# A change to a kernel

A Trainium2 kernel in raw Bass. Each change is traced through the code before it is run; then its result is given, and at the end why.

## The inputs

From the reference program:

~~~python
D_MODEL = 2048
BATCH = 1
SEQ = 256
DEPTH = 1
RET_HEADS = 8
RET_QK_DIM = 128
RET_V_DIM = 256
RET_QK_WIDTH = RET_HEADS * RET_QK_DIM
RET_V_WIDTH = RET_HEADS * RET_V_DIM
RET_CHUNK = 128
ROPE_BASE = 10000.0
S5_GROUP = 16
S5_WIDTH = D_MODEL // 2
S5_GROUPS = S5_WIDTH // S5_GROUP
S5_STATE = 64
DT_MIN = 1e-3
DT_MAX = 1e-1
D_FF = -(-8 * D_MODEL // (3 * 256)) * 256
NORM_EPS = 1e-6
GN_EPS = 1e-5
IN_SIZES = (RET_QK_WIDTH, RET_QK_WIDTH, RET_V_WIDTH, RET_V_WIDTH, S5_WIDTH, D_MODEL, D_MODEL)
IN_WIDTH = sum(IN_SIZES)
IN_SPLITS = tuple(int(s) for s in np.cumsum(IN_SIZES)[:-1])
BRANCH_WIDTH = D_MODEL // 2
N_BRANCH = 3
ATTN_HEAD_DIM = 128
ATTN_HEADS = BRANCH_WIDTH // ATTN_HEAD_DIM
ATTN_WIDTH = ATTN_HEADS * ATTN_HEAD_DIM
MOBA_BLOCK = 256
MOBA_TOPK = 3
QUERY_CHUNK = 64
GLA_HEADS = 4
GLA_VAL_DIM = BRANCH_WIDTH // GLA_HEADS
GLA_KEY_DIM = GLA_VAL_DIM // 2
GLA_KEY_WIDTH = GLA_HEADS * GLA_KEY_DIM
GLA_VAL_WIDTH = GLA_HEADS * GLA_VAL_DIM
CONV_K = 3
def setup_inputs(seed=0):
    out = dict(first_inputs(seed))
    for name, value in second_inputs(seed + 1).items():
        if name != "x":
            out[name + "_2"] = value
    return out
def setup_inputs(seed=0):
    import zlib
    import numpy as np
    out = dict(_drawn_inputs(seed))
    spreads = {}
    factors = {'ssm_a_re': 64.0,
     'norm1_w_2': 3.236,
     'gla_b_2': 8.0,
     'gla_norm_w_2': 40.344,
     'norm2_w_2': 16.528,
     'final_norm_w_2': 8.537}
    for name, (base, spread) in spreads.items():
        noise = np.random.default_rng([zlib.crc32(name.encode()), seed]).standard_normal(out[name].shape)
        drawn = base * np.exp(spread * noise) if base else spread * noise
        out[name] = __import__('jax').numpy.asarray(drawn.astype(out[name].dtype))
    for name, factor in factors.items():
        out[name] = (out[name] * factor).astype(out[name].dtype)
    return out
~~~

## The kernel

This version passes the check below. Parts that the changes do not touch are left out, as marked.

~~~python
from contextlib import ExitStack
import concourse.bass as bass
from concourse import mybir
F32 = mybir.dt.float32
F32R = mybir.dt.float32r
I32 = mybir.dt.int32
ALU = mybir.AluOpType
ACT = mybir.ActivationFunctionType
AX_X = mybir.AxisListType.X
P = 128
T = 256
D = 2048
# ... lines 13 to 35 left out
class Phase:
    def __init__(self, iters, blocks, outs, summed=False, beside=1):
        self.iters, self.blocks, self.outs, self.summed, self.beside = iters, blocks, outs, summed, beside
        self.opens = False
        self.tiles = [n for kind, n in blocks if kind == W]
        self.asides = len(blocks) - len(self.tiles)
        assert len(self.tiles) % SLOTS == 0 and outs % 2 == 0
        self.offsets = [sum(n for _, n in blocks[:j]) * P * P for j in range(len(blocks))]
        self.words = sum(n for _, n in blocks) * P * P
    def uses(self, g, m):
        return g * (len(self.tiles) // SLOTS) + (self.first_block // SLOTS + m // SLOTS + 1)
    def weight_count(self, g, m):
        return g * len(self.tiles) + (self.first_weight + m + 1)
    def out_count(self, g, o):
        return g * self.outs + (self.first_out + o + 1)
# ... lines 51 to 55 left out
    def tiles_of(self, m):
        return self.tiles[m] if m < len(self.tiles) else KT
def schedule():
    w = (W, KT)
    a = (ADA, KT)
    ph = {
        "ada": Phase(8, [w] * 4, 0, summed=True),
        "u": Phase(2, [w] * 4 + [a] * 2, 4, beside=2),
        "heads": Phase(4, [w, w, w, a, w, w, a, w, w, w, a, w, w, a, w, w, a], 12),
        "ret": Phase(4, [w] * 8, 8),
        "glu": Phase(4, [w, w, a] * 4, 12, beside=2),
# ... lines 67 to 80 left out
        ph[name].opens = True
    block = weight = out = 0
    aside = [0, 0]
    for p in ph.values():
        p.first_block, p.first_weight, p.first_out, p.first_aside = block, weight, out, list(aside)
# ... lines 86 to 91 left out
def one(n):
    return bass.ds(n, 1)
class Own:
    def __init__(self, eng, sem):
        self.eng, self.sem, self.base, self.per, self.g, self.k, self.shift = eng, sem, 0, 0, 0, 0, 0
# ... lines 97 to 103 left out
    def mark(self, ins):
        ins.then_inc(self.sem, 1)
        self.k += 1
        return self.g * self.per + (self.base + self.k - self.shift)
    def step(self, ins):
        self.eng.wait_ge(self.sem, self.mark(ins))
# ... lines 110 to 113 left out
def program(nc, dram, out):
    ph = schedule()
    with ExitStack() as ctx:
        def sb(stack, name, shape, dt=F32):
            return stack.enter_context(nc.sbuf_tensor(name, shape, dt))
        def sem(name):
            return ctx.enter_context(nc.semaphore(name))
        raw, hi, lo = [], [], []
        for s in range(SLOTS):
            with ExitStack() as shared:
                raw.append(sb(shared, f"ring_raw{s}", [P, KT, P]))
            lo.append(sb(ctx, f"ring_lo{s}", [P, KT, P], F32R))
            hi.append(sb(ctx, f"ring_hi{s}", [P, KT, P], F32R))
# ... lines 127 to 133 left out
        gain = sb(ctx, "gain", [P, 4, KT])
# ... lines 135 to 253 left out
                    go_rstd = sb(early, "go_rstd", [P, T])
                    att_q = [sb(early, f"att_q{i}", [P, T]) for i in range(2)]
                    att_k = [sb(early, f"att_k{i}", [P, T]) for i in range(2)]
                    att_v = [sb(early, f"att_v{i}", [P, T]) for i in range(2)]
                with ExitStack() as late:
                    mixed = sb(late, "mixed_split", [P, KT, 2 * T], F32R)
                    with ExitStack() as conv:
                        cb = sb(conv, "conv_b", [P, T])
                        cc = sb(conv, "conv_c", [P, T])
                        cu = sb(conv, "conv_u", [P, T])
                        cp = sb(conv, "conv_p", [P, T + 2])
                        cy = sb(conv, "conv_y", [P, T])
                    mg = [sb(late, f"mg{i}", [P, T]) for i in range(2)]
                    br = [sb(late, f"br{i}", [P, T]) for i in range(3)]
                    y_out = sb(late, "y_out", [P, T])
            with ExitStack() as ffn:
                f2 = sb(ffn, "ffn2_split", [P, FF, 2 * T], F32R)
                f2_a = [sb(ffn, f"ffn2_a{i}", [P, T]) for i in range(2)]
                f2_b = [sb(ffn, f"ffn2_b{i}", [P, T]) for i in range(2)]
                f2_t = [sb(ffn, f"ffn2_t{i}", [P, T]) for i in range(2)]
                y_down = sb(ffn, "y_down", [P, T])
        def bank(name):
            return ctx.enter_context(nc.psum_tensor(name, [P, 2 * T], F32))
        acc = [bank("acc0"), bank("acc1")]
        p_turn, p_score, p_o, p_norm, p_z, p_y = (bank(n) for n in ("p_turn", "p_score", "p_o", "p_norm", "p_z", "p_y"))
        raw_in = [sem(f"raw_in{s}") for s in range(SLOTS)]
        slot_free = [sem(f"slot_free{s}") for s in range(SLOTS)]
        hi_done, lo_done = sem("hi_done"), sem("lo_done")
        half_done, evac_done = sem("half_done"), sem("evac_done")
        c_in, x_in, bias_in, start_in, late_in = (sem(n) for n in ("c_in", "x_in", "bias_in", "start_in", "late_in"))
        ones_set, part_done = sem("ones_set"), sem("part_done")
        c_tanh, c_done = sem("c_tanh"), sem("c_done")
        sq_done, sums_done, std_done = sem("sq_done"), sem("sums_done"), sem("std_done")
        sq_used = sem("sq_used")
        n_done, n_hi, h_done = sem("n_done"), sem("n_hi"), sem("h_done")
        dve_own, act_own, pool_own = sem("dve_own"), sem("act_own"), sem("pool_own")
        s5_trig, s5_params = sem("s5_trig"), sem("s5_params")
        s5_b_in = [sem(f"s5_b_in{i}") for i in range(2)]
        s5_c_in = [sem(f"s5_c_in{i}") for i in range(2)]
        z_done, x_half, x_ready = sem("z_done"), sem("x_half"), sem("x_ready")
        scan_core, scan_done, y_part = sem("scan_core"), sem("scan_done"), sem("y_part")
        s5_y_done, s5_sq, s5_in, s5_tanh, s5_m, s5_hi, s5_done = (
            sem(n) for n in ("s5_y_done", "s5_sq", "s5_in", "s5_tanh", "s5_m", "s5_hi", "s5_done"))
        R = {n: sem("ret_" + n) for n in ("rope", "decay", "turned", "scored", "v_n", "masked", "summed", "o", "mean",
                                          "dev", "sq", "var", "std", "tanh", "out", "hi", "done")}
        A = {n: sem("att_" + n) for n in ("turned", "scored", "v_n", "max", "exp", "p", "p_turned", "p_t", "summed",
                                          "hi", "done")}
        B = {n: sem("gla_" + n) for n in ("qk", "turned", "scored", "v_n", "intra", "kv", "s1", "states", "summed", "o",
                                          "var", "std", "tanh", "out", "hi", "done")}
        B0 = {n: sem("gate_" + n) for n in ("hi", "lo", "down", "half", "ad", "z", "zb", "abs", "ln", "log", "cum", "decays", "norm", "zero")}
        gr_tanh, gs_tanh, gb_tanh, mm_done, mm_hi, mm_split = (
            sem(n) for n in ("gr_tanh", "gs_tanh", "gb_tanh", "mm_done", "mm_hi", "mm_split"))
        m_done = sem("m_done")
        f_tanh, f_done, f_hi, f_split = sem("f_tanh"), sem("f_done"), sem("f_hi"), sem("f_split")
        cv_done, cv_hi, cv_split = sem("cv_done"), sem("cv_hi"), sem("cv_split")
        t0_done, mt_done, mx_done, mx_hi, mx_split = (sem(n) for n in ("t0_done", "mt_done", "mx_done", "mx_hi", "mx_split"))
        y_done = sem("y_done")
        out_ready, out_sent = sem("out_ready"), sem("out_sent")
        aside_in, aside_free = [[sem(f"aside_{n}{k}") for k in range(2)] for n in ("in", "free")]
        aside = {"u": [aside_y, aside_r], "heads": [aside_y], "glu": [aside_u, aside_s], "out1": [aside_u, aside_s], "ffa": aside_f}
        BY_POOL = {"glu": (0, 1), "out1": (1,), "ffa": (1,)}
        aside_mul, mod_done = [sem("aside_mul0"), sem("aside_mul1")], sem("mod_done")
        aside_after = {"glu": (s5_done, HALF), "ffa": (y_done, KT)}
        BY_PE = (0, 2, 4)
        block = ctx.enter_context(nc.Block())
        def opening(g):
            return isinstance(g, int) and g == 0
        def bodies(eng, p, first=0, last=0):
            for g in range(first):
                yield g
            if p.iters - last == first + 1:
                yield first
            elif p.iters - last > first:
                with eng.Fori(first, p.iters - last) as g:
                    yield g
            for g in range(p.iters - last, p.iters):
                yield g
        S5_Z = [0, 2, 4, 6]
        S5_Y = [4, 6, 8, 10]
        S5_FIRST = {"heads": 0, "ret": 4}
        S5_TAIL = [m - len(ph["ret"].tiles) for m in S5_Y if m >= len(ph["ret"].tiles)]
        def s5_due(name, g, m, lead=0):
            n = len(ph[name].tiles)
            due = []
            for i, at in enumerate(S5_Y):
                back = (at - lead) // n
# ... lines 340 to 346 stand in the diff
            before = {"glu": (0, 0), "out1": (0, 8), "ffa": (0, 12)}[name]
            return ph[name].asides_in(i % 2) * g + (before[i % 2] + i // 2 + 1)
        @block.sync
        def _(sp):
            sp.dma_start(c_act[:], dram["c_rows"]).then_inc(c_in, 16)
            for name, p in ph.items():
                for g in bodies(sp, p, first=name in ("ada", "glu")):
                    m = i = 0
                    for at in GLU_OPENING if name == "glu" and opening(g) else range(len(p.blocks)):
                        (kind, n), offset = p.blocks[at], p.offsets[at]
                        src = dram["w_" + name][g, offset:offset + n * P * P].rearrange("(p c) -> p c", p=P)
                        if kind == W:
                            if not (p.summed and isinstance(g, int)):
                                sp.wait_ge(slot_free[m % SLOTS], p.uses(g, m) - 1)
                            sp.dma_start(raw[m % SLOTS][:, 0:n, :].rearrange("p k c -> p (k c)"),
                                         src).then_inc(raw_in[m % SLOTS], 16)
                            m += 1
                        else:
                            count = p.aside_count(g, i)
                            if name in aside_after:
                                sp.wait_ge(*aside_after[name])
                            k = i % p.beside
                            if not isinstance(count, int) or count > 1:
                                sp.wait_ge(aside_free[k], count - 1)
                            sp.dma_start(aside[name][k][:], src).then_inc(aside_in[k], 16)
                            i += 1
            for kt in range(0, KT, 2):
                sp.wait_ge(out_ready, kt + 2)
                sp.dma_start(out[kt:kt + 2].rearrange("k p t -> p k t"), x[:, kt:kt + 2, :]).then_inc(out_sent, 16)
            sp.wait_ge(out_sent, 16 * KT // 2)
        @block.tensor
        def _(pe):
            mm = nc.tensor.matmul
            def product(p, g, o, pieces):
                count = p.out_count(g, o)
                dst = acc[o % 2]
                if not isinstance(count, int) or count > 2:
                    pe.wait_ge(evac_done, count - 2)
                for i, (m, t0, n, moving, k0) in enumerate(pieces):
                    whole, s = p.tiles_of(m), m % SLOTS
                    if t0 == 0:
                        pe.wait_ge(lo_done, p.weight_count(g, m))
                    for t in range(n):
                        end = i == len(pieces) - 1 and t == n - 1
                        mm(dst[:], hi[s][:, t0 + t, :], moving[:, k0 + t, :], start=i == 0 and t == 0, stop=False,
                           skip_group_check=True)
                        ins = mm(dst[:, T:], lo[s][:, t0 + t, :], moving[:, k0 + t, 0:T], start=False, stop=end,
                                 skip_group_check=True)
                    if t0 + n == whole:
                        ins.then_inc(slot_free[s], 1)
                    elif i == len(pieces) - 1:
                        ins.then_inc(part_done, 1)
            def opening_pair(p, ready):
                pe.wait_ge(lo_done, p.weight_count(0, 1))
                if p.first_out:
                    pe.wait_ge(evac_done, p.first_out)
                for t in range(KT):
                    pe.wait_ge(h_done, ready + t + 1)
                    for o in range(2):
                        mm(acc[o][:], hi[o][:, t, :], h[:, t, :], start=t == 0, stop=False, skip_group_check=True)
                        ins = mm(acc[o][:, T:], lo[o][:, t, :], h[:, t, 0:T], start=False, stop=t == KT - 1,
                                 skip_group_check=True)
                        if t == KT - 1:
                            ins.then_inc(slot_free[o], 1)
            def add_squares(stage):
                if stage:
                    pe.wait_ge(std_done, stage)
                for kt in range(KT):
                    pe.wait_ge(sq_done, KT * stage + kt + 1)
                    mm(p_norm[:, 0:T], ones[:], tile[kt % 2][:], start=kt == 0, stop=kt == KT - 1).then_inc(sq_used, 1)
            def add_features(stage):
                pe.wait_ge(sq_used, KT * (stage + 1))
                mm(p_norm[:, 0:T], ones[:], sq_sum[:], start=True, stop=True).then_inc(sums_done, 1)
            def s5_steps(name, g, m, tail=False):
                base = 4 * S5_FIRST[name]
                for i, tile in s5_due(name, g, m):
                    ut = g + tile // 4
                    pe.wait_ge(s5_c_in[i % 2], 32 * g + 16 * (tile // 2 + 1))
                    pe.wait_ge(scan_done, 4 * g + (tile + 1))
                    if i == 0 and not (isinstance(ut, int) and ut == 0):
                        pe.wait_ge(s5_y_done, ut)
                    for c in range(2):
# ... lines 429 to 553 left out
            def gate_down():
                pe.wait_ge(B0["lo"], 1)
# ... lines 556 to 653 left out
        def _(act):
# ... lines 655 to 657 left out
            def split_hi(p, g, m):
                n, s = p.tiles_of(m), m % SLOTS
                act.wait_ge(raw_in[s], p.uses(g, m) * 16)
                run(hi[s][:, 0:n, :], raw[s][:, 0:n, :], COPY).then_inc(hi_done, 1)
# ... lines 662 to 671 left out
            def ahead(p, g, m, end=False):
                if not (end and m + 2 >= len(p.tiles) or p.opens and opening(g) and m < 2):
                    split_hi(p, g, m + 2)
            def evacuated(p, g, o):
                act.wait_ge(evac_done, p.out_count(g, o))
            def ada_aside(name, g, i, tile):
# ... lines 678 to 682 left out
                run(mod[:, one(tile)], ada_sum[:, 5:6], ACT.Identity, bias=b_ada[:, one(tile)], scale=0.5).then_inc(mod_done, 1)
# ... lines 684 to 699 left out
            def split_h(stage, shift=None):
                with act.Fori(0, KT // 8) as q:
                    for b in range(8):
# ... lines 703 to 706 left out
                        else:
                            ins = run(h[:, k, 0:T], normed[:, k, T:], ACT.Identity, bias=mod[:, one(8 * q + (shift + b))])
# ... lines 709 to 769 left out
            def ret_step(r, g, i, n):
# ... lines 771 to 784 left out
                elif r == 5:
                    act.wait_ge(R["out"], n)
                    run(ret[:, 2 * g + i - 1, :, 0:T], o_t[:], COPY, scale=0.5).then_inc(R["hi"], 1)
            start()
            p = ph["u"]
            for g in range(p.iters):
                for m in range(4):
                    ahead(p, g, m)
# ... lines 793 to 795 left out
            for g in bodies(act, p, first=1):
                own.enter(4, g, first=1)
                for m in range(12):
                    i, r = divmod(m, 6)
                    ahead(p, g, m)
# ... lines 801 to 804 left out
                    if r == 3:
# ... lines 806 to 808 left out
                        run(scores[:, 0:T], lag[:], ACT.Exp, scale=log_g[:, one(n)])
                        run(scores[:, T:], lag[:, 0:P], ACT.Exp, scale=log_g[:, one(n)]).then_inc(R["decay"], 1)
# ... lines 811 to 814 left out
            for g in bodies(act, p, first=1, last=1):
                own.enter(4, g, first=1)
                for m in range(8):
                    ahead(p, g, m)
# ... lines 819 to 826 left out
                    if opening(g) and m < 3:
                        ret_step((1, 2, 4)[m], ph["heads"].iters, 0, HEADS)
                    s5_steps("ret", g, m, early=False)
                own.leave(1 if isinstance(g, int) else p.iters - 2)
            def gate_s(p, g, o, i):
                evacuated(p, g, o)
                tile_gate = gate[:, 4 * g + i, 0:T]
                run(tile_gate, tile_gate, ACT.Tanh, scale=0.5).then_inc(gs_tanh, 1)
            def glu_halves(p, g, o, m, i):
                half_out(p, g, o, m, part=4 * g + (i + 1))
                half_out(p, g, o + 1, m)
                evacuated(p, g, o + 1)
                run(val_b[:], val_b[:], ACT.Tanh, scale=0.5).then_inc(gb_tanh, 1)
            def merged_hi(g, i):
                act.wait_ge(mm_done, 4 * g + (i + 1))
                run(merged[:, 4 * g + i, 0:T], val_a[:], COPY, scale=0.5).then_inc(mm_hi, 1)
            p = ph["glu"]
            for g in bodies(act, p, first=1):
                if opening(g):
                    for m in range(4):
                        ahead(p, g, m)
                        half_out(p, g, m, m)
                        gate_s(p, g, m, m)
                        if m in S5_TAIL:
                            s5_steps("ret", ph["ret"].iters, m, early=False, tail=True)
# ... lines 852 to 859 stand in the diff
                    for i in range(4):
                        if i == 0:
                            ahead(p, g, 0)
                        half_out(p, g, 3 * i, 2 * i)
                        ahead(p, g, 2 * i + 1)
                        gate_s(p, g, 3 * i, i)
                        ada_aside("glu", g, i, 4 * g + (3 * KT + 8 + i))
                        glu_halves(p, g, 3 * i + 1, 2 * i + 1, i)
                        if i < 3:
                            ahead(p, g, 2 * i + 2)
                        merged_hi(g, i)
            def down(p, stage, y, blocks, updates=None):
                for g in bodies(act, p, last=updates == 3):
                    end = updates == 3 and isinstance(g, int)
                    for m in range(4 * blocks):
                        ahead(p, g, m, end)
                        if m % blocks == blocks - 1:
                            o = m // blocks
                            half_out(p, g, o, m)
                            if p.asides and o == 1:
                                ada_aside("out1", g, 1, 2 * g + (4 * KT + 9))
                            if updates is None:
                                evacuated(p, g, o)
                            else:
                                act.wait_ge(y_done, 4 * g + (16 * updates + o + 1))
                            square_of(stage, y[:, 4 * g + o, :], 4 * g + o, o % 2)
            def ffn(p, pair0, dst, first, a, t):
                for g in bodies(act, p, first=p.opens):
                    for i in range(4):
                        ahead(p, g, 2 * i)
                        half_out(p, g, 2 * i, 2 * i)
                        ahead(p, g, 2 * i + 1)
# ... lines 892 to 919 left out
            run(wa_hi[:], wa_raw[:], COPY).then_inc(B0["hi"], 1)
# ... lines 921 to 940 left out
            def att_step(r, g, i, n):
# ... lines 942 to 952 left out
                else:
                    act.wait_ge(A["summed"], n)
                    run(o_att[:, 4 * g + i - 1, 0:T], p_o[:, 0:T], COPY).then_inc(A["hi"], 1)
            p = ph["att"]
            for g in bodies(act, p, first=1):
                for m in range(12):
                    i, r = divmod(m, 3)
                    ahead(p, g, m)
# ... lines 961 to 967 left out
            def gla_step(r, g, i, n):
# ... lines 969 to 986 left out
                elif r == 5:
# ... lines 988 to 990 left out
                    ins.then_inc(B["hi"], 1)
            p = ph["gla"]
            for g in bodies(act, p, first=1):
                for m in range(12):
                    i, r = divmod(m, 6)
                    ahead(p, g, m)
# ... lines 997 to 1002 left out
            for g in bodies(act, p, first=1):
                for m in range(12):
                    ahead(p, g, m)
# ... lines 1006 to 1012 left out
            for g in bodies(act, p):
                for m in range(4):
                    ahead(p, g, m)
# ... lines 1016 to 1019 left out
            for g in bodies(act, p):
                for i in range(2):
                    ahead(p, g, 4 * i)
                    half_out(p, g, 5 * i, 4 * i)
                    ahead(p, g, 4 * i + 1)
                    evacuated(p, g, 5 * i)
                    run(mg[0][:], mg[0][:], ACT.Tanh, scale=0.5)
                    half_out(p, g, 5 * i + 1, 4 * i + 1)
                    ahead(p, g, 4 * i + 2)
                    evacuated(p, g, 5 * i + 1)
                    run(mg[1][:], mg[1][:], ACT.Tanh, scale=0.5).then_inc(mt_done, 1)
                    half_out(p, g, 5 * i + 2, 4 * i + 2, part=2 * g + (KT + i + 1))
                    half_out(p, g, 5 * i + 3, 4 * i + 2)
                    ahead(p, g, 4 * i + 3)
                    half_out(p, g, 5 * i + 4, 4 * i + 3)
                    act.wait_ge(mx_done, 2 * g + (i + 1))
                    run(mixed[:, 2 * g + i, 0:T], br[0][:], COPY, scale=0.5).then_inc(mx_hi, 1)
            down(ph["out2"], 5, x, 1, updates=2)
            std_of(5)
            split_hi(ph["ff2"], 0, 2)
            split_h(3)
            split_hi(ph["ff2"], 0, 3)
            ffn(ph["ff2"], FF, f2, 0, f2_a, f2_t)
            down(ph["down2"], 6, x, 3, updates=3)
            std_of(6)
        @block.vector
        def _(dve):
            v = nc.vector
            own = Own(dve, dve_own)
            tt, stt = v.tensor_tensor, v.scalar_tensor_tensor
            MUL, ADD, SUB = ALU.mult, ALU.add, ALU.subtract
            def split_lo(p, g, m):
                n, s = p.tiles_of(m), m % SLOTS
                dve.wait_ge(hi_done, p.weight_count(g, m))
                tt(lo[s][:, 0:n, :], raw[s][:, 0:n, :], hi[s][:, 0:n, :], SUB).then_inc(lo_done, 1)
            def ahead(p, g, m, end=False):
                if not (end and m + 2 >= len(p.tiles) or p.opens and opening(g) and m < 2):
                    split_lo(p, g, m + 2)
            def evac(p, g, o, dst, own_use=False):
                count = p.out_count(g, o)
                dve.wait_ge(half_done, count)
                tt(dst, acc[o % 2][:, 0:T], half[o % 2][:], ADD).then_inc(evac_done, 1)
                if own_use:
                    dve.wait_ge(evac_done, count)
            def ada(weights, landed, done, count, i, tile):
                dve.wait_ge(landed, 16 * count)
                v.tensor_tensor_reduce(weights, weights, c_act[:], 1.0, 0.0, MUL, ADD, ada_sum[:, i:i + 1]).then_inc(done, 1)
                dve.wait_ge(done, count)
                own.step(stt(mod[:, one(tile)], ada_sum[:, i:i + 1], 0.5, b_ada[:, one(tile)], MUL, ADD))
            def ada_aside(name, g, i, tile):
                k = i % ph[name].beside
                ada(aside[name][k][:], aside_in[k], aside_free[k], ph[name].aside_count(g, i), i, tile)
            def one_plus(i, n, t0):
                own.step(stt(gain[:, i, :], mod[:, t0:t0 + KT], 1.0, gains[:, n, :], ADD, MUL))
            def gated(i, n, t0):
                own.step(tt(gain[:, i, :], mod[:, t0:t0 + KT], gains[:, n, :], MUL))
            def inverse_std(stds):
# ... lines 1077 to 1083 stand in the diff
                    dve.wait_ge(n_hi, k + (16 * stage + 1))
                    if shift is None:
                        ins = tt(h[:, k, T:], normed[:, k, T:], h[:, k, 0:T], SUB)
                    else:
                        ins = stt(h[:, k, T:], normed[:, k, T:], mod[:, one(shift_at)], h[:, k, 0:T], ADD, SUB)
                    ins.then_inc(h_done, 1)
                LEAD, STEP = 2, 7
                for k in range(LEAD):
                    scaled(k)
                with dve.Fori(0, (KT - LEAD) // STEP) as q:
                    for b in range(STEP):
                        scaled(STEP * q + (b + LEAD))
                        split(STEP * q + b, STEP * q + ((shift or 0) + b))
                for k in range(KT - LEAD, KT):
                    split(k, (shift or 0) + k)
            def residual(y, i, stds):
                inverse_std(stds)
                with dve.Fori(0, KT // 4) as q:
                    own.enter(4, q)
                    marks = []
                    for b in range(4):
                        k = 4 * q + b
                        marks.append(own.mark(stt(y[:, k, :], y[:, k, :], gain[:, i, one(k)], rstd[:], MUL, MUL)))
                    for b in range(4):
                        k = 4 * q + b
# ... lines 1109 to 1116 left out
                t = [s5_t[:, n, :] for n in range(12)]
                tt(t[1], s5_a[:, 0, :], t[0], MUL)
                own.step(tt(t[2], s5_a[:, 1, :], t[0], MUL))
                half_op(t[5], t[2], 1.0 / TURN, MUL)
                half_op(t[5], t[5], ROUND, ADD)
                half_op(t[5], t[5], -ROUND, ADD)
                own.step(stt(t[3], t[5], -TURN_HI, t[2], MUL, ADD))
                own.step(stt(t[3], t[5], -TURN_LO, t[3], MUL, ADD))
                tt(t[6], s5_a[:, 0, :], s5_a[:, 0, :], MUL)
                own.step(tt(t[7], s5_a[:, 1, :], s5_a[:, 1, :], MUL))
                own.step(tt(t[6], t[6], t[7], ADD))
                v.reciprocal(t[6], t[6])
                v.tensor_scalar(t[3], t[3], PI_IN, -PI_IN, ALU.min, ALU.max).then_inc(s5_params, 1)
            v.memset(ones[:], 1.0).then_inc(ones_set, 1)
            v.memset(eps[:, 0:1], NORM_EPS)
            v.memset(eps[:, 1:2], GN_EPS).then_inc(ones_set, 1)
            dve.wait_ge(c_tanh, 1)
            own.step(stt(c_act[:], c_tanh_half[:], 1.0, c_act[:], ADD, MUL))
            dve.wait_ge(bias_in, 16)
            p = ph["ada"]
            for g in bodies(dve, p, first=1):
                own.enter(4, g, first=1)
                for j in range(4):
                    ada(raw[j][:].rearrange("p k c -> p (k c)"), raw_in[j], slot_free[j], p.uses(g, j), j, 4 * g + j)
                own.leave(1 if isinstance(g, int) else p.iters - 1)
# ... lines 1142 to 1150 stand in the diff
            for g in range(p.iters):
                for o in range(4):
                    ahead(p, g, o)
                    if o >= 2:
                        ada_aside("u", g, o - 2, 2 * g + (2 * KT + o - 2))
                    evac(p, g, o, u[:, 4 * g + o, :])
            def carry_on(xs, now, to, frm):
                re, neg_im = xs[:, 0, :], xs[:, 1, :]
                stt(re[:, to], re[:, frm], now[:, 0:1], re[:, to], MUL, ADD)
                own.step(stt(neg_im[:, to], neg_im[:, frm], now[:, 0:1], neg_im[:, to], MUL, ADD))
                stt(re[:, to], neg_im[:, frm], now[:, 1:2], re[:, to], MUL, ADD)
                return stt(neg_im[:, to], re[:, frm], now[:, 2:3], neg_im[:, to], MUL, ADD)
            def s5_last(name, g, m):
                for i, tile in s5_due(name, g, m, lead=1):
                    dve.wait_ge(scan_core, 4 * g + (tile + 1))
                    carry_on(s5_x[i % 2], s5_now[i % 2], slice(2, T, 2), slice(1, T - 1, 2)).then_inc(scan_done, 1)
            def s5_steps(name, g, m, tail=False):
                first = S5_FIRST[name]
                if not tail and m in S5_Z:
                    i = S5_Z.index(m)
                    s = 4 * g + (4 * first + i)
                    dve.wait_ge(x_half, s + 1)
                    xs, now = s5_x[i % 2], s5_now[i % 2]
                    stt(xs[:, 0, :], p_z[:, 0:T], now[:, 32:33], xs[:, 0, :], MUL, ADD)
                    own.step(stt(xs[:, 1, :], p_z[:, T:], now[:, 33:34], xs[:, 1, :], MUL, ADD))
                    carry_on(xs, now, slice(1, T, 2), slice(0, T, 2)).then_inc(x_ready, 1)
                if (S5_TILES // HALF - 1) in [i for i, _ in s5_due(name, g, m)]:
# ... lines 1178 to 1180 left out
                    stt(s5_y[:], u[:, ut, :], s5_d[:, one(ut)], p_y[:, 0:T], MUL, ADD).then_inc(s5_y_done, 1)
# ... lines 1182 to 1187 left out
                    stt(y_ssm[:, ut, T:], s5_y[:], 0.5, y_ssm[:, ut, 0:T], MUL, SUB).then_inc(s5_done, 1)
# ... lines 1189 to 1199 left out
            def ret_after(r, g, i, n):
# ... lines 1201 to 1206 left out
                elif r == 5:
                    dve.wait_ge(R["hi"], n)
                    done = ret[:, 2 * g + i - 1, :, :]
                    stt(done[:, :, T:], o_t[:], 0.5, done[:, :, 0:T], MUL, SUB).then_inc(R["done"], 1)
# ... lines 1211 to 1218 left out
            for g in bodies(dve, p, first=1):
                prev = [not opening(g), True]
                own.enter(2 + len(ADA_AT) + 4 * 3 + 1 + 2 * sum(prev), g, first=1)
                for m in range(12):
# ... lines 1223 to 1228 left out
                    ahead(p, g, m)
# ... lines 1230 to 1244 left out
            for g in bodies(dve, p, first=1):
                own.enter(4 * 2 + (3 + 2 if opening(g) else 4 + 1), g, first=1)
                for m in range(8):
                    s5_last("ret", g, m)
                    ahead(p, g, m)
# ... lines 1250 to 1260 left out
                        stt(m_ret[:, d, :], m_ret[:, d, :], 1.0, val_a[:], ADD, MUL).then_inc(m_done, 1)
                        dve.wait_ge(m_done, d + 1)
                    s5_steps("ret", g, m)
                own.leave(1 if isinstance(g, int) else p.iters - 1)
            gated(1, 1, 2 * KT)
            p = ph["glu"]
            def glu_merge(p, g, o, i):
                d = 4 * g + i
                evac(p, g, o, val_a[:])
                evac(p, g, o + 1, val_b[:], own_use=True)
                dve.wait_ge(gb_tanh, d + 1)
                own.step(stt(val_b[:], val_b[:], 1.0, val_a[:], ADD, MUL))
                own.step(stt(gate[:, d, 0:T], gate[:, d, 0:T], 1.0, val_b[:], ADD, MUL))
                stt(val_a[:], gate[:, d, 0:T], 0.5, m_ret[:, d, :], MUL, ADD).then_inc(mm_done, 1)
            def merged_lo(g, i):
                d = 4 * g + i
                dve.wait_ge(mm_hi, d + 1)
                stt(merged[:, d, T:], val_a[:], 0.5, merged[:, d, 0:T], MUL, SUB).then_inc(mm_split, 1)
            for g in bodies(dve, p, first=1):
                own.enter(4 * 2 + 2 * opening(g), g, first=1)
                if opening(g):
                    for m in range(4):
                        ahead(p, g, m)
                        evac(p, g, m, gate[:, 4 * g + m, 0:T])
                        if m in S5_TAIL:
                            s5_steps("ret", ph["ret"].iters, m, tail=True)
# ... lines 1287 to 1296 stand in the diff
                        if i == 0:
                            ahead(p, g, 0)
                        evac(p, g, 3 * i, gate[:, 4 * g + i, 0:T])
                        ahead(p, g, 2 * i + 1)
                        glu_merge(p, g, 3 * i + 1, i)
                        if i < 3:
                            ahead(p, g, 2 * i + 2)
                        merged_lo(g, i)
                own.leave(1 if opening(g) else p.iters - 1)
            p = ph["out1"]
            for g in bodies(dve, p):
                own.enter(1, g)
                for o in range(4):
                    ahead(p, g, o)
                    evac(p, g, o, y1[:, 4 * g + o, :])
                    if o == 0:
                        ada_aside("out1", g, 0, 2 * g + (4 * KT + 8))
                own.leave(p.iters)
            dve.wait_ge(mod_done, 16 + 4)
            one_plus(2, 2, 4 * KT)
            residual(y1, 1, 2)
            split_lo(ph["ffa"], 0, 2)
            norm(1, 3, lambda k: gain[:, 2, one(k)], 3 * KT)
            split_lo(ph["ffa"], 0, 3)
            def ffn(name, pair0, dst, first, a, b, t, with_ada=False):
                p = ph[name]
                for g in bodies(dve, p, first=p.opens):
                    own.enter(4 + 2 * with_ada, g, first=p.opens)
                    for i in range(4):
                        f = 4 * g + i
                        ahead(p, g, 2 * i)
# ... lines 1328 to 1330 left out
                        ahead(p, g, 2 * i + 1)
# ... lines 1332 to 1336 left out
                        stt(dst[:, f + first, T:], a[i % 2][:], 0.5, dst[:, f + first, 0:T], MUL, SUB).then_inc(f_split, 1)
# ... lines 1338 to 1343 left out
            for g in bodies(dve, p):
                for m in range(12):
                    ahead(p, g, m)
# ... lines 1347 to 1349 left out
            split_lo(ph["att"], 0, 2)
            norm(2, 5, lambda k: gains[:, 4, one(k)])
            split_lo(ph["att"], 0, 3)
            dve.wait_ge(late_in, 16 * 9)
            dve.wait_ge(B0["hi"], 1)
            tt(wa_lo[:], wa_raw[:], wa_hi[:], SUB).then_inc(B0["lo"], 1)
            v.tensor_scalar(gla_norm[:], gla_norm[:], 0.5, None, MUL).then_inc(B0["norm"], 1)
# ... lines 1357 to 1359 left out
            def gate_log():
# ... lines 1361 to 1363 left out
                own.step(stt(a_in[:], a_in[:], 0.0, a_out[:], ALU.min, SUB))
# ... lines 1365 to 1376 left out
            def att_after(r, g, i, n):
                if r == 0:
                    dve.wait_ge(A["scored"], n)
                    slope = slopes[:, one(4 * g + i - 1)]
# ... lines 1381 to 1384 left out
                elif r == 2:
                    dve.wait_ge(A["hi"], n)
                    done = o_att[:, 4 * g + i - 1, :]
                    tt(done[:, T:], p_o[:, 0:T], done[:, 0:T], SUB).then_inc(A["done"], 1)
            p = ph["att"]
            for g in bodies(dve, p, first=1):
                peeled = opening(g)
                own.enter(3 * (3 if peeled else 4) + 2 * peeled, g, first=1)
                for m in range(12):
# ... lines 1394 to 1397 left out
                    ahead(p, g, m)
# ... lines 1399 to 1415 left out
            def gla_after(r, g, i, n):
# ... lines 1417 to 1427 left out
                elif r == 5:
                    dve.wait_ge(B["hi"], n)
                    for j in range(2):
                        done = o_gla[:, head, j, :]
                        ins = stt(done[:, T:], go[:, j, :], gla_norm[:, j:j + 1], done[:, 0:T], MUL, SUB)
                    ins.then_inc(B["done"], 1)
            p = ph["gla"]
            for g in bodies(dve, p, first=1):
                prev = [not opening(g), True]
                own.enter(3 * sum(prev) + 3 * opening(g), g, first=1)
                for m in range(12):
                    i, r = divmod(m, 6)
                    n = 2 * g + i
                    ahead(p, g, m)
# ... lines 1442 to 1460 left out
            for g in bodies(dve, p, first=1):
                own.enter(4 * 4 + 3 * opening(g), g, first=1)
                for m in range(12):
                    ct, r = 4 * g + m // 3, m % 3
                    ahead(p, g, m)
# ... lines 1466 to 1472 left out
                    elif r == 2:
# ... lines 1474 to 1478 left out
                        tt(y_conv[:, ct, T:], cy[:], y_conv[:, ct, 0:T], SUB).then_inc(cv_split, 1)
                own.leave(1 if isinstance(g, int) else p.iters - 1)
            p = ph["mrg0"]
            for g in bodies(dve, p, first=1):
                for m in range(4):
                    ahead(p, g, m)
# ... lines 1485 to 1489 left out
            for g in bodies(dve, p):
                own.enter(2 * 2, g)
                for i in range(2):
                    d = 2 * g + i
                    for r in range(5):
                        if r in (0, 1, 2, 4):
                            ahead(p, g, 4 * i + min(r, 3))
# ... lines 1497 to 1505 left out
                    stt(mx[:, T:], br[0][:], 0.5, mx[:, 0:T], MUL, SUB).then_inc(mx_split, 1)
                own.leave(p.iters)
            def into_residual(name, y, updates, blocks, last=0):
                p = ph[name]
                for g in bodies(dve, p, last=last):
                    for m in range(4 * blocks):
                        ahead(p, g, m, last and isinstance(g, int))
                        if m % blocks == blocks - 1:
                            o = m // blocks
# ... lines 1515 to 1519 left out
            norm(3, 6, lambda k: gains[:, 5, one(k)])
            split_lo(ph["ff2"], 0, 2)
            split_lo(ph["ff2"], 0, 3)
            ffn("ff2", FF, f2, 0, f2_a, f2_b, f2_t)
            into_residual("down2", y_down, 3, 3, last=1)
            inverse_std(7)
# ... lines 1526 to 1528 left out
        def _(pool):
# ... lines 1530 to 1544 left out
            def s5_powers():
                MUL, ADD, SUB = ALU.mult, ALU.add, ALU.subtract
# ... lines 1547 to 1561 left out
                own.step(tt(t[11], t[7], a_im, MUL))
                tt(t[8], t[8], t[9], ADD)
                own.step(tt(t[10], t[10], t[11], SUB))
                tt(s5_p[:, :, 32], t[8], t[6], MUL)
                own.step(tt(t[10], t[10], t[6], MUL))
                scaled(s5_p[:, :, 33], s5_p[:, :, 32], -1.0)
                own.step(scaled(s5_p[:, :, 34], t[10], -1.0))
                for k in range(LEVELS):
                    re, im, neg, again = power[k]
                    scaled(neg, im, -1.0)
                    ins = scaled(again, re, 1.0)
                    if k + 1 < LEVELS:
                        tt(t[5], re, re, MUL)
                        tt(t[6], im, im, MUL)
                        own.step(tt(t[7], re, im, MUL))
                        scaled(power[k + 1][1], t[7], 2.0)
                        own.step(tt(power[k + 1][0], t[5], t[6], SUB))
                ins.then_inc(s5_params, 1)
            def ada_aside(name, g, i):
                buffer, k = aside[name][i % 2], i % 2
                pool.wait_ge(aside_in[k], 16 * ph[name].aside_count(g, i))
                tt(buffer[:], buffer[:], c_act[:], ALU.mult).then_inc(aside_mul[k], 1)
            RUN = 16
            up = [(d, 2 * d - 1, 2 * d) for d in (2, 4, 8)]
            across = [(d, d + RUN - 1, RUN) for d in (16, 32, 64, 128)]
# ... lines 1587 to 1592 stand in the diff
                    pool.wait_ge(x_ready, 2 * g + (i + 1))
                    xs = s5_x[i]
                    for level, (back, first, stride) in enumerate(levels):
                        n = (T - 1 - first) // stride + 1
                        end = first + stride * (n - 1) + 1
                        to = slice(first, end, stride)
                        frm = slice(first - back, end - back, stride)
                        k = back.bit_length() - 1
                        by = s5_now[i][:, 4 * k:4 * k + 4].rearrange("p (a c) -> p a c", c=2)
                        prod = s5_prod[:, :, :, 0:n]
                        own.step(tt(prod, xs[:, :, frm].unsqueeze(1).to_broadcast([P, 2, 2, n]),
                                    by.unsqueeze(3).to_broadcast([P, 2, 2, n]), ALU.mult))
                        own.step(tt(xs[:, :, to], prod[:, :, 0, :], xs[:, :, to], ALU.add))
                        ins = tt(xs[:, :, to], prod[:, :, 1, :], xs[:, :, to], ALU.add)
                        if level == len(levels) - 1:
                            ins.then_inc(scan_core, 1)
                        else:
                            own.step(ins)
                    pool.wait_ge(scan_core, 2 * g + (i + 1))
                own.leave(S5_TILES // 2)
            for g in bodies(pool, ph["glu"]):
                for i in range(4):
                    ada_aside("glu", g, i)
            clear_sum(1)
            for g in bodies(pool, ph["out1"]):
# ... lines 1618 to 1630 left out
def layouts(i):
    import numpy as np
    ph = schedule()
    a = {k: np.asarray(v) for k, v in i.items()}
    out = {}
    def put(name, blocks):
        p = ph[name]
        flat = np.empty((p.iters, p.words), np.float32)
        it = iter(blocks)
        for g in range(p.iters):
            for off, (kind, n) in zip(p.offsets, p.blocks):
# ... lines 1642 to 1739 left out
~~~

## The check

Each version is built for the chip and then run in the instruction-level simulator with its race detector on. The run must end, and the outputs must be finite and agree with the reference within bounds. A version can fail by a data race, a semaphore race, a deadlock, NaN or inf, wrong values, a read of memory that it has not written, or a refusal by the build. The simulator fills memory that was never written with NaN and refuses most reads of bytes that still belong to an earlier tile. The race detector takes semaphore waits and drains, with what follows from them, as order. Queue order serves between TensorE's matmuls and transposes, except in the row-tile case below; on another engine it does not order a compute instruction's write after an earlier compute instruction's read, whatever the distance. It also counts as data races, when nothing orders them, two engines on one PSUM bank and 32-partition quadrant, reads included; two matmuls from different row tiles of one tiling mode into one bank and quadrant; and two Pool instructions in which different Q7 cores both read or both write the same 16 partitions, the cores being counted from each operand's start partition. A wait on an engine's compute instruction covers its earlier compute instructions. Most reads of SBUF or PSUM bytes last written under another tensor's name are refused, padding included.

## Change 1, to the kernel above

~~~diff
--- before.py
+++ after.py
@@ -340,7 +340,7 @@
                 if (at - lead) % n == m and not (back and opening(g)):
                     due.append((i, 4 * (S5_FIRST[name] - back) + i))
             return due
-        GLU_OPENING = [0, 1, 3, 4, 6, 7, 2, 9, 5, 10, 8, 11]
+        GLU_OPENING = [0, 1, 3, 4, 6, 7, 9, 2, 10, 5, 8, 11]
         ret_flat = ret[:].rearrange("p h j c -> p (h j) c")
         gla_flat = o_gla[:].rearrange("p h j c -> p (h j) c")
         def pool_count(name, g, i):
@@ -852,8 +852,8 @@
                         if m + 1 in S5_TAIL:
                             s5_steps("ret", ph["ret"].iters, m, early=True, tail=True)
                     for i in range(4):
+                        glu_halves(p, g, 4 + 2 * i, 4 + i, i)
                         ahead(p, g, 4 + i)
-                        glu_halves(p, g, 4 + 2 * i, 4 + i, i)
                         merged_hi(g, i)
                         ada_aside("glu", g, i, 4 * g + (3 * KT + 8 + i))
                 else:
@@ -1077,7 +1077,8 @@
                 dve.wait_ge(std_done, stds)
                 own.step(v.reciprocal(rstd[:], rstd[:]))
             def norm(stage, stds, by, shift=None):
-                inverse_std(stds)
+                if stds:
+                    inverse_std(stds)
                 def scaled(k):
                     stt(normed[:, k, T:], x[:, k, :], by(k), rstd[:], MUL, MUL).then_inc(n_done, 1)
                 def split(k, shift_at):
@@ -1142,9 +1143,9 @@
                 if isinstance(g, int):
                     s5_angles()
             one_plus(0, 0, KT)
-            split_lo(ph["u"], 0, 0)
+            inverse_std(1)
             split_lo(ph["u"], 0, 1)
-            norm(0, 1, lambda k: gain[:, 0, one(k)], 0)
+            norm(0, None, lambda k: gain[:, 0, one(k)], 0)
             split_lo(ph["u"], 0, 2)
             split_lo(ph["u"], 0, 3)
             p = ph["u"]
@@ -1287,10 +1288,10 @@
                         if m + 1 in S5_TAIL:
                             s5_last("ret", ph["ret"].iters, m)
                     for i in range(4):
-                        ahead(p, g, 4 + i)
                         if i:
                             dve.wait_ge(mm_split, i)
                         glu_merge(p, g, 4 + 2 * i, i)
+                        ahead(p, g, 4 + i)
                         merged_lo(g, i)
                 else:
                     for i in range(4):
@@ -1587,6 +1588,9 @@
             down = [(d, 3 * d - 1, 2 * d) for d in (8, 4, 2)]
             levels = up + across + down
             s5_powers()
+            p, n = ph["u"], ph["u"].tiles_of(0)
+            pool.wait_ge(hi_done, p.weight_count(0, 0))
+            tt(lo[0][:, 0:n, :], raw[0][:, 0:n, :], hi[0][:, 0:n, :], ALU.subtract).then_inc(lo_done, 1)
             with pool.Fori(0, S5_TILES // 2) as g:
                 own.enter(2 * (3 * len(levels) - 1), g)
                 for i in range(2):
~~~

### Trace

1. Hunks in diff order.
 - `GLU_OPENING`: block order for the first `glu` trip on `sp`; `raw_in`, `slot_free`, `aside_in`, `aside_free`.
 - Scalar opening branch of `glu`: `ahead(p, g, 4 + i)` moves behind `glu_halves`.
 - `norm`: `inverse_std` becomes conditional on `stds`.
 - Vector start: `split_lo(ph["u"], 0, 0)` goes, `inverse_std(1)` comes before `split_lo(ph["u"], 0, 1)`, `norm(0, None, ...)`.
 - Vector opening branch of `glu`: `ahead` moves behind `glu_merge`.
 - Pool: after `s5_powers()`, a wait on `hi_done`, then `lo[0] = raw[0] - hi[0]`, incrementing `lo_done`.

2. `GLU_OPENING`. Blocks are `[w, w, a] * 4`, so weights sit at 0,1,3,4,6,7,9,10 and asides at 2,5,8,11. The new list visits weights in that order and asides in that order, so m and i still match their offsets. Does a DMA now block something needed? Block 9 (m=6, slot 2) waits only for slot 2's previous tile. Block 2 waits `s5_done` at HALF, which comes from the tail in the m<4 part. Block 10 (m=7) follows it. Block 8 (i=2, k=0) needs aside 0 freed, which belongs to trip i=0; block 11 needs aside 1 freed, in trip i=1. Block 0 of g=1 (tile 8) is wanted by `ahead(6)` in trip i=2, after both. No cycle.

3. The `glu` moves on Scalar and Vector. Trip i uses tile 4+i. The m<4 part has already split tiles up to 5 (m=3 splits 5), so trips 0 and 1 have theirs; tile 6 is split at the end of trip 0 and tile 7 at the end of trip 1, before trips 2 and 3. `glu_halves` waits for Vector's evacuation of o+1, and `glu_merge` waits for `gb_tanh`; neither now stands behind a split of tile 6+i. Then Scalar does `split_hi`, Vector's `ahead` waits `hi_done`, and `merged_hi`/`merged_lo` follow. `val_a` is rewritten in trip i only after `mm_split` reaches i. This closes.

4. `norm(0, None, ...)`. `inverse_std(1)` still runs first on Vector, and its reciprocal is an `own.step`, which waits for itself. The other printed calls pass 3, 5, 6, so they keep their call. The `own` count is unchanged. Closed.

5. Pool operands. `raw[0]`, `hi[0]` and `lo[0]` are all SBUF, which Pool may reach. `raw` is released before `lo` is allocated, so the two may share bytes; the subtraction is then in place, element for element, as Vector's was. `hi_done >= weight_count(0,0)` comes after Scalar's read of `raw[0]`, which itself waited for the DMA. Operands close.

6. Semaphore `lo_done`. Every printed increment before the change is Vector's, in tile order, so value k meant tiles up to k are split. Weight base for `u` is set in left-out lines; call it B, so `weight_count(0,0)` is B+1 and (0,1) is B+2. Now Vector issues tile 1, then all of `norm(0)`, then tiles 2 and 3; Pool issues tile 0 after `s5_powers`.
 `opening_pair` does `pe.wait_ge(lo_done, p.weight_count(0, 1))`, that is B+2, then reads `lo[0]` and `lo[1]`. Which increments can give B+2? Vector's tile 1 and Pool's tile 0, or Vector's tile 1 and Vector's tile 2.

7. Does anything hold Vector's tile 2 behind Pool's tile 0? `split_lo(ph["u"], 0, 2)` waits only `hi_done` at B+3, which Scalar increments. `norm` waits `n_hi`, from Scalar. Neither passes through Pool's new instruction. Vector's tile 2 does not wait for PE's `wait_ge` either, so it is no later than that wait by any printed order. On Pool the subtraction stands behind the whole `s5_powers` chain of stepped instructions, with `LEVELS` rounds, so lateness is plausible.
 If `u` went through `product` instead, it would wait B+1 for tile 0, which Vector's tile 1 alone meets. Either route leaves the wait ambiguous.

8. Consequence on late Pool: PE reads `lo[0]` before Pool writes it, a data race on top. With Pool early, the values are right, yet the wait still has two possible sets of increments. The Trainium skill describes the engines as independent processors that synchronize only through semaphores, so Pool and Vector have no order of their own here.

9. Later waits on `lo_done`, such as for tile 2 at B+3, have the same ambiguity: tiles 1, 2, 3 from Vector already make B+3.

10. Weighing: `glu` reordering and the `norm` split hold. The ambiguous `lo_done` count is there on every schedule; the unordered read of `lo[0]` is its result and depends on timing. The forecast is a semaphore race on `lo_done`, with a data race on `lo[0]` as the runner-up.

Verdict before the run: it fails with a semaphore race (chance of passing: 8 in 100).

### Result

The version failed with a semaphore race.

~~~text
SemaphoreRace: DVE (I-14175) increments semaphore 109:lo_done from 2 to 3 and is not ordered after PE (I-1332)'s wait for it >= 2, which can be met by Pool (I-18536) (incremented it to 1) and also by this update: on hardware the wait may pass after either.
~~~

## Trying a fix

Steps 6 and 7 found it: PE's wait for `lo_done` >= 2 wants Pool's tile 0 and Vector's tile 1, but DVE I-14175, the 2-to-3 increment for tile 2, is not ordered after Pool's. Tile 2's split needs a wait for both; Pool's work can stay.

~~~diff
--- before.py
+++ after.py
@@ -1147,4 +1147,5 @@
             split_lo(ph["u"], 0, 1)
             norm(0, None, lambda k: gain[:, 0, one(k)], 0)
+            dve.wait_ge(lo_done, ph["u"].weight_count(0, 1))
             split_lo(ph["u"], 0, 2)
             split_lo(ph["u"], 0, 3)
~~~

Every Vector increment from tile 2 on now follows the two that PE's wait counts, so later counts are unique, and `lo[0]` is written before PE reads it. No count changes. Vector now depends on `s5_powers`, but PE's first product needed Pool anyway, so a new cycle is unlikely. The main risk is a hidden fault: left-out waits in `s5_powers`, or an order that the moved `ahead` calls in `glu` used to supply. A pass is likely. Chance of passing: 85 in 100.

The patched version passed the check.

The pass confirms that Vector's wait for `lo_done`, placed before `split_lo(ph["u"], 0, 2)`, cures the race in the simulator; the patched version was not run on a chip. Vector's tiles 2 and 3 can no longer be split ahead of Pool's tile 0. The same wait for one increment before tile 1 would also serve, but would hold `norm` too.

## Why change 1 failed

The rule behind the message: with increments of 1, as on `lo_done` here, a wait for a count has one meaning only if an increment that it does not count is ordered after the wait, or after the increments that it does count. Before the change every printed `lo_done` increment was Vector's, in tile order, which gave each count one meaning.

A chip could be harmed (not run): with Pool late behind `s5_powers()`, PE would multiply with `lo[0]` before its subtraction. The Trainium skill's architecture page says engines synchronize only through semaphores.

The trace in hindsight. The forecast was right. Steps 6 and 7 decided it. The base called B and the call that makes PE's first wait rested on left-out lines; the message's wait for 2 fits `opening_pair` with B = 0. Step 7's late Pool is a possible schedule, but in the reported run Pool had made the first increment. The unordered read of `lo[0]` in step 8 is closed in the patched version by the same wait, since the count of 2 now includes Pool's increment. The passing run keeps the `glu` and `norm` edits and supports steps 2 to 4 in the simulator, though it tested none of these hunks alone.

To carry over. When one of several in-order increments of a counting semaphore moves to another engine, check that each increment that a wait does not count is ordered after that wait, or after all the increments that it counts, the moved one included.
